# A change to a kernel

A Trainium2 kernel in Tile for eight cores. Each change is traced through the code before it is run; then its result is given, and at the end why.

## The inputs

From the reference program:

~~~python
D_MODEL = 1024
BATCH = 1
SEQ = 256
DEPTH = 1
DEC_BATCH = 1
DEC_SEQ = 2048
PAST_LEN = 128
GLA_HEADS = 4
GLA_WIDTH = D_MODEL // 2
GLA_DV = GLA_WIDTH // GLA_HEADS
GLA_DK = GLA_DV // 2
GLA_KWIDTH = GLA_HEADS * GLA_DK
GLA_GATE_RANK = 16
GLA_GATE_TAU = 16.0
GLA_CHUNK = 64
SGU_HEADS = 4
SGU_WIDTH = D_MODEL // 4
SGU_HEAD_DIM = SGU_WIDTH // SGU_HEADS
SGU_CHUNK = 128
POOL_WINDOWS = (2, 4, 8, 16)
POOL_GROUPS = len(POOL_WINDOWS)
POOL_WIDTH = D_MODEL // 4
POOL_GROUP_DIM = POOL_WIDTH // POOL_GROUPS
MIX_WIDTH = GLA_WIDTH + SGU_WIDTH + POOL_WIDTH
D_FF = ((8 * D_MODEL // 3 + 127) // 128) * 128
EPS = 1e-6
IN_PARTS = (GLA_KWIDTH, GLA_KWIDTH, GLA_WIDTH, GLA_WIDTH, 2 * GLA_GATE_RANK,
            SGU_WIDTH, SGU_WIDTH, POOL_WIDTH)
IN_WIDTH = sum(IN_PARTS)
IN_SPLITS = tuple(int(s) for s in np.cumsum(IN_PARTS)[:-1])
kernel_name = "hybrid_gla_sgu_pool_encoder"
_first_inputs = setup_float32
_narrow_inputs = setup_float32
~~~

The reference program's inputs, by name, type and shape, before any split over the cores:

~~~text
x_prompt: bfloat16 [1, 256, 1024]
x_sample: bfloat16 [1, 2048, 1024]
norm1_g: bfloat16 [1, 1024]
w_in: bfloat16 [1, 1024, 2336]
gla_gate_w2: bfloat16 [1, 2, 16, 256]
gla_gate_b: bfloat16 [1, 2, 256]
gla_norm_g: bfloat16 [1, 512]
sgu_ln_g: bfloat16 [1, 256]
sgu_ln_b: bfloat16 [1, 256]
sgu_w: bfloat16 [1, 4, 128, 128]
sgu_b: bfloat16 [1, 4, 128]
pool_w: bfloat16 [1, 4, 64, 64]
pool_scale: bfloat16 [1, 256]
w_o: bfloat16 [1, 1024, 1024]
norm2_g: bfloat16 [1, 1024]
w_ffn_in: bfloat16 [1, 1024, 5632]
conv_w: bfloat16 [1, 3, 2816]
conv_b: bfloat16 [1, 2816]
w_ffn_out: bfloat16 [1, 2816, 1024]
norm_f: bfloat16 [1024]
~~~

## The kernel

This version passes the check below. Parts that the changes do not touch are left out, as marked.

~~~python
import numpy as np
import ml_dtypes
import concourse.bass as bass
from concourse import libnrt, mybir
from concourse.kernels.custom_comms.mesh import (
    tile_mesh_allgather_device,
    tile_mesh_alltoall_device,
)
RG = [list(range(8))]
BF = mybir.dt.bfloat16
F32 = mybir.dt.float32
AF = mybir.ActivationFunctionType
OP = mybir.AluOpType
EPS = 1e-6
NT = 290
SB_ROW = 110
def input_shard_spec():
    return {}
def _consts():
    j = np.arange(128)[:, None]
    i = np.arange(128)[None, :]
    f = np.float32
# ... lines 23 to 48 left out
def _table():
    t = np.zeros((8, 128, 36), np.float32)
    for r in range(8):
        t[r, :, 0:8] = r > 0
        t[r, :, 8:16] = r < 7
        t[r, :, 16:24] = r > 0
        t[r, :, 24:32] = r < 7
        t[r, :, 32:36] = [r > 0, r < 7, r > 0, r < 7]
    return t
BW = 288 + 136 + 136
# ... lines 59 to 62 left out
            def m(src, t0, n, size):
                tt = t0 + np.arange(n)[None, :]
                ss = np.asarray(src)[:, None]
                lo, hi = np.maximum(tt - h, 0), np.minimum(tt + h, size)
                return ((ss >= lo) & (ss < hi)) / (hi - lo) - (ss == tt)
# ... lines 68 to 77 left out
def kernel(tc, ins, outs):
    nc = tc.nc
    V, S, G, T = nc.vector, nc.scalar, nc.gpsimd, nc.tensor
    x_p, x_s = ins["x_prompt"][0], ins["x_sample"][0]
    carr, coff = _consts()
    cdram = nc.inline_tensor(carr, name="ctab")
    tdram = nc.inline_tensor(_table(), name="rtab")
    bdram = nc.inline_tensor(_bands(), name="btab")
    PE, ACT, DVE = mybir.EngineType.PE, mybir.EngineType.Activation, mybir.EngineType.DVE
    from contextlib import ExitStack
    with ExitStack() as es:
# ... lines 89 to 91 left out
        def ps(shape, dt=F32, name="ps"):
            return pp.tile(shape, dt, tag="ps", name=name)
# ... lines 94 to 96 left out
        xs = cp.tile([128, 2, 1024], BF, name="xs")
        xm = cp.tile([128, 1024], BF, name="xm")
        xh = mp.tile([32, 1024], BF, name="xh")
        xc = mp.tile([128, 1024], BF, name="xc")
        cb = cp.tile([128, carr.shape[1]], BF, name="cb")
        tab = cp.tile([128, 36], F32, name="tab")
        bands = mp.tile([128, 4, BW], BF, name="bands")
        wz = cp.tile([128, 512], BF, name="wz")
        stg1 = mp.tile([128, 128], BF, name="stg1")
        stg = mp.tile([128, 128], BF, name="stg")
        eps = cp.tile([128, 1], F32, name="eps")
        w2a = mp.tile([33, 512], BF, name="w2a")
        lrT = mp.tile([33, 384], BF, name="lrT")
        hT = mp.tile([128, 8, 512], BF, name="hT")
        KD = mp.tile([128, 2, 2, 384], BF, name="KD")
        QP = mp.tile([128, 3, 2, 2, 2, 128], BF, name="QP")
        Vt = mp.tile([128, 3, 512], BF, name="Vt")
        SS = mp.tile([128, 8, 128], BF, name="SS")
# ... lines 115 to 118 left out
        V.memset(eps[:], EPS)
        V.memset(lrT[0:32, :], 0.0)
        V.memset(lrT[32:33, :], 1.0)
        V.memset(stg[:], 0.0)
        V.memset(xm[32:64, :], 0.0)
        V.memset(xm[64:128, :], 0.0)
        V.memset(KD[:, :, :, 288:384], 0.0)
        V.memset(hT[:, :, 320:384], 0.0)
        V.memset(SS[:, 0, 0:64], 0.0)
        V.memset(SS[:, 7, 64:128], 0.0)
        S.dma_start(out=stg1[0:8, :], in_=ins["norm1_g"][0].rearrange("(a b) -> a b", b=128))
        r_sp = nc.sync.partition_id()
        nc.sync.dma_start(out=xm[0:32, :], in_=x_p[bass.ds(r_sp * 32, 32), :])
        for t in range(2):
            nc.sync.dma_start(
                out=xs[:, t, :], in_=x_s[bass.ds(r_sp * 256 + t * 128, 128), :]
            )
        nc.sync.dma_start(out=cb[:], in_=cdram[:, :])
        r_g = nc.gpsimd.partition_id()
        r_v = nc.vector.partition_id()
        G.dma_start(out=xh[0:8, :], in_=x_s[bass.ds((r_g * 256 + 2040) % 2048, 8), :])
        G.dma_start(out=xh[8:16, :], in_=x_s[bass.ds((r_g * 256 + 256) % 2048, 8), :])
        G.dma_start(out=xh[16:24, :], in_=x_p[bass.ds((r_g * 32 + 248) % 256, 8), :])
        G.dma_start(out=xh[24:32, :], in_=x_p[bass.ds((r_g * 32 + 32) % 256, 8), :])
        G.memset(QP[:].rearrange("p a b c d e -> p (a b c d e)"), 0.0)
        G.memset(Vt[32:64, 2, :], 0.0)
        G.memset(Vt[64:128, 2, :], 0.0)
# ... lines 146 to 150 left out
        def wpiece(name):
            return wp.tile([128, 2048], BF, tag="w", name=name)
        def wload_cols(src, c0, name, gate=None):
            t = wpiece(name)
            v = t[:].rearrange("p (k n) -> p k n", k=8)
            d = nc.sync.dma_start(out=v, in_=src[:, :, c0 : c0 + 256])
            if gate is not None:
                after(d, gate)
            if src is w_1:
                n = len(ffn_loads)
                after(d, 1 if n < 11 else 2)
                ffn_loads.append(d)
            return v
        def wload_rows(src, k0, name, gate=None):
            t = wpiece(name)
            v = t[:].rearrange("p (k n) -> p k n", k=2)
            d = nc.sync.dma_start(out=v, in_=src[:, k0 : k0 + 2, :])
            if gate is not None:
                after(d, gate)
            return v
        wlr = mp.tile([128, 8, 32], BF, name="wlr")
        nc.sync.dma_start(out=wlr[:], in_=w_in[:, :, 1536:1568])
        for d in range(2):
            nc.sync.dma_start(
                out=w2a[16 * d : 16 * d + 16, 256 * d : 256 * d + 256],
                in_=ins["gla_gate_w2"][0, d],
            )
        nc.sync.dma_start(
            out=w2a[32:33, :],
            in_=ins["gla_gate_b"][:, :, :].rearrange("a d k -> a (d k)"),
        )
        nc.sync.dma_start(out=xc[:], in_=x_p[bass.ds((r_sp // 4) * 128, 128), :])
        wk = wload_cols(w_in, 256, "wk")
        wv = [wload_cols(w_in, 512, "wv0"), wload_cols(w_in, 768, "wv1")]
        wq = wload_cols(w_in, 0, "wq")
        wg = [wload_cols(w_in, 1024, "wg0"), wload_cols(w_in, 1280, "wg1")]
        wsr = mp.tile([128, 4, 128], BF, name="wsr")
        nc.sync.dma_start(out=wsr[:], in_=ins["sgu_w"][0].rearrange("h t s -> t h s"))
        wvs = wload_cols(w_in, 1824, "wvs")
        wxp = wload_cols(w_in, 2080, "wxp")
        wu = wload_cols(w_in, 1568, "wu")
        lnp = mp.tile([128, 2, 256], BF, name="lnp")
        pwr = mp.tile([128, 2, 64], BF, name="pwr")
        for src, out in ((ins["sgu_ln_g"], 0), (ins["sgu_ln_b"], 1)):
            nc.sync.dma_start(out=lnp[:, out, :], in_=src[:, :].partition_broadcast(128).rearrange("p a n -> p (a n)"))
        nc.sync.dma_start(out=pwr[:], in_=ins["pool_w"][0].rearrange("(q g) c d -> (g c) q d", g=2))
        nc.sync.dma_start(out=tab[:], in_=tdram[bass.ds(r_sp, 1), :, :].rearrange("a p n -> p (a n)"))
        nc.sync.dma_start(out=bands[:], in_=bdram[bass.ds(r_sp, 1), :, :].rearrange("a p (w n) -> p (a w) n", w=4))
        wo = [None] * 4
        def after(d, g):
            tc.add_manual_dep(
                d.ins,
                gates_[g].ins.name,
                mybir.DependencyInfo(mybir.DependencyClass.Sync, mybir.DependencyReason.DATA),
                reason="keep the queue free for the exchanges",
            )
        rows = {}
        n = 0
        for nm, src, cnt in (
            ("gng", ins["gla_norm_g"][0], 4),
            ("psc", ins["pool_scale"][0], 2),
            ("g2", ins["norm2_g"][0], 8),
            ("cbias", ins["conv_b"][0], 22),
            ("gf", ins["norm_f"][:], 8),
        ):
            G.dma_start(out=stg[n : n + cnt, :], in_=src.rearrange("(a b) -> a b", b=128))
            rows[nm] = n
            n += cnt
        G.dma_start(
            out=stg[n : n + 66, :],
            in_=ins["conv_w"][0].rearrange("t (a b) -> (t a) b", b=128),
        )
        rows["cw"] = n
        n += 66
        assert n == SB_ROW
        G.dma_start(out=stg[n : n + 4, :], in_=ins["sgu_b"][0])
        pwb = mp.tile([128, 2, 128], BF, name="pwb")
        G.memset(pwb[:], 0.0)
        MIX = cp.tile([128, 8, NT], BF, name="MIX")
        G.memset(MIX[:, :, 256:258], 0.0)
        def C(k):
            a, b = coff[k]
            return cb[:, a:b]
        ident, ones = C("id"), C("one")
        mo = tc.manual_schedule(engines={PE, ACT, DVE})
        mo.__enter__()
        def warm(n, cols=512):
            p = ps([128, 512])
            for _ in range(n):
                T.matmul(p[:, 0:cols], wz[:, 0:128], wz[:, 0:cols], start=True, stop=True)
        ss1 = cp.tile([128, 5], F32, name="ss1")
        rs1 = cp.tile([128, 5], F32, name="rs1")
        xn = mp.tile([128, 5, 1024], BF, name="xn")
        srcs = [xs[:, 0, :], xs[:, 1, :], xm[:], xc[:], xh[:]]
        def rstd(out, in_, tmp):
            S.activation(tmp, in_, AF.Ln, bias=eps[0 : in_.shape[0]])
            S.activation(out, tmp, AF.Exp, scale=-0.5)
        def norm1_sq(t, act=True):
            junk = sp.tile([128, 1024], BF, tag="junk", name="junk")
            s = srcs[t]
            n = s.shape[0]
            if act:
                S.activation(junk[0:n], s, AF.Square, scale=1.0 / 32, accum_out=ss1[0:n, t : t + 1])
            else:
                V.tensor_tensor_reduce(junk[0:n], s, s, 1.0 / 1024, 0.0, OP.mult, OP.add, ss1[0:n, t : t + 1])
        def norm1_rs(t):
            n = srcs[t].shape[0]
            lt = sp.tile([128, 1], F32, tag="lt", bufs=5, name="lt")
            rstd(rs1[0:n, t : t + 1], ss1[0:n, t : t + 1], lt[0:n])
        def norm1_xn(t):
            n = srcs[t].shape[0]
            V.tensor_scalar(xn[0:n, t, :], srcs[t], rs1[0:n, t : t + 1], None, OP.mult)
        warm(4)
        norm1_sq(2)
        norm1_sq(0)
        norm1_rs(0)
        norm1_rs(2)
        norm1_sq(1, False)
        norm1_xn(0)
        norm1_rs(1)
        norm1_xn(1)
        norm1_xn(2)
        warm(9)
        pst1 = ps([128, 128], BF)
        T.transpose(pst1[:], stg1[:], ident)
        vec1 = cp.tile([128, 8], F32, name="vec1")
        warm(2)
        pt4 = [ps([128, 2, 2, 128], BF) for _ in range(4)]
        ptm = ps([128, 8, 128], BF)
        def xT(t):
            for k in range(8):
                T.transpose(pt4[k // 2][:, k % 2, t, :], xn[:, t, 128 * k : 128 * k + 128], ident)
        xT(0)
        xT(1)
        for k in range(8):
            T.transpose(ptm[:, k, :], xn[:, 2, 128 * k : 128 * k + 128], ident)
        warm(3)
        V.tensor_copy(vec1[:], pst1[:, 0:8])
        def hev(k, act):
            src = pt4[k // 2][:, k % 2].rearrange("p a b -> p (a b)")
            if act:
                S.activation(hT[:, k, 0:256], src, AF.Copy, scale=vec1[:, k : k + 1])
            else:
                V.tensor_scalar(hT[:, k, 0:256], src, vec1[:, k : k + 1], None, OP.mult)
        for k in (4, 5, 6, 7):
            hev(k, True)
        for k in (0, 1, 2, 3):
            hev(k, False)
        V.tensor_tensor(
            hT[:, :, 256:288],
            ptm[:, :, 0:32],
            vec1[:].unsqueeze(2).to_broadcast([128, 8, 32]),
            OP.mult,
        )
        p = ps([32, 288])
        for i, k in enumerate((0, 4, 1, 5, 2, 6, 3, 7)):
            T.matmul(p[:], wlr[:, k, :], hT[:, k, 0:288], start=i == 0, stop=i == 7)
        kT = mp.tile([128, 2, 288], BF, name="kT")
        qT = mp.tile([128, 2, 288], BF, name="qT")
        def featmm(w, c0, n0=0, n1=288):
            p = ps([128, n1 - n0])
            for k in range(8):
                T.matmul(p[:], w[:, k, c0 : c0 + 128], hT[:, k, n0:n1], start=k == 0, stop=k == 7)
            return p
        norm1_sq(3, False)
        S.copy(lrT[0:32, 0:288], p[:])
        norm1_rs(3)
        norm1_xn(3)
        LA = mp.tile([128, 3, 512], BF, name="LA")
        pk0 = ps([128, 288])
        for k in range(4):
            T.matmul(pk0[:], wk[:, k, 0:128], hT[:, k, 0:288], start=k == 0, stop=False)
        zz, na = [], []
        for c in range(3):
            z = ps([128, 512])
            T.matmul(z[:], lrT[:, 128 * c : 128 * c + 128], w2a[:], start=True, stop=True)
            zz.append(z)
            na.append(sp.tile([128, 512], F32, tag="na", bufs=3, name="na"))
        for c in range(2):
            S.activation(na[c][:], zz[c][:], AF.Abs)
        V.tensor_scalar(na[2][:], zz[2][:], 0.0, None, OP.max)
        V.scalar_tensor_tensor(na[2][:], na[2][:], 2.0, zz[2][:], OP.mult, OP.subtract)
        def ze(c):
            S.activation(na[c][:], na[c][:], AF.Exp, scale=-1.0)
        def zl(c):
            S.activation(na[c][:], na[c][:], AF.Ln, bias=1.0)
        def zo(c):
            V.scalar_tensor_tensor(LA[:, c, :], zz[c][:], 0.0, na[c][:], OP.min, OP.subtract)
        for k in range(4, 8):
            T.matmul(pk0[:], wk[:, k, 0:128], hT[:, k, 0:288], start=False, stop=k == 7)
        ze(0)
        ze(1)
# ... lines 343 to 350 left out
        def vmm(c):
            n = 128 if c < 2 else 32
            p = ps([n, 512])
            for k in range(8):
                for hf in range(2):
                    T.matmul(
                        p[:, 256 * hf : 256 * hf + 256],
                        hT[:, k, 128 * c : 128 * c + n],
                        wv[hf][:, k, :],
                        start=(k == 0 and hf == 0),
# ... lines 361 to 364 left out
        def vev(c, p):
            n = 128 if c < 2 else 32
            S.copy(Vt[0:n, c, :], p[:])
        pv0 = vmm(0)
        zo(1)
        zo(2)
        E1 = mp.tile([128, 3, 2, 2, 128], BF, name="E1")
        E2 = mp.tile([128, 3, 2, 2, 128], BF, name="E2")
        XE = mp.tile([128, 3, 2, 2, 4], F32, name="XE")
        px = ps([128, 3, 4, 4])
        g4s = []
        for c in range(3):
            n = 128 if c < 2 else 32
            pg = ps([128, 4, n])
            for d in range(2):
# ... lines 380 to 394 left out
        def e1(c):
            g4, n = g4s[c]
            S.activation(E1[:, c, :, :, 0:n], g4, AF.Exp)
        KTM = mp.tile([128, 3, 4, 128], BF, name="KTM")
        KVs = mp.tile([128, 2, 4, 128], F32, name="KVs")
        SB = mp.tile([128, 8, 144], BF, name="SB")
        DS = cp.tile([128, 2, 2, 2], F32, name="DS")
        DH = cp.tile([128, 2, 8], BF, name="DH")
        DM = cp.tile([128, 2, 2], F32, name="DM")
        KVm = mp.tile([128, 2, 2, 128], F32, name="KVm")
        def span(c):
            return (128 * c, 128 * c + 128) if c < 2 else (256, 288)
        def kd(c):
            a, b = span(c)
            V.tensor_tensor(
                KD[:, :, :, a:b],
                kT[:, :, a:b].unsqueeze(1).to_broadcast([128, 2, 2, b - a]),
                E2[:, c, :, :, 0 : b - a],
                OP.mult,
            )
        def kt(c, cp_):
            pt = ps([128, 4, 128], BF)
            for dp in range(4):
                T.transpose(pt[:, dp, :], KD[:, dp // 2, dp % 2, 128 * c : 128 * c + 128], ident)
            cp_(KTM[:, c], pt[:])
# ... lines 420 to 446 left out
        def qp(c, hh):
            a, b = span(c)
            hs = slice(64 * hh, 64 * hh + 64)
            V.tensor_tensor(
                QP[hs, c, :, :, hh, 0 : b - a],
                qT[hs, :, a:b].unsqueeze(1).to_broadcast([64, 2, 2, b - a]),
                E1[hs, c, :, :, 0 : b - a],
                OP.mult,
            )
# ... lines 456 to 471 left out
        def sbd(d):
            first, last = (0, 1) if d == 0 else (1, 0)
            for q in range(2):
                dp = 2 * d + q
                V.scalar_tensor_tensor(
                    SB[:, :, d * 64 + q * 16 : d * 64 + q * 16 + 16],
                    KVs[:, first, dp, :].rearrange("p (r e) -> p r e", e=16),
                    XE[:, last, d, q, 0:1],
                    KVs[:, last, dp, :].rearrange("p (r e) -> p r e", e=16),
                    OP.mult,
                    OP.add,
                )
# ... lines 484 to 499 left out
        RB = mp.tile([128, 8, 144], BF, name="RB")
# ... lines 501 to 524 left out
        S.activation(qT[:, 1, :], pq1[:], AF.Copy, scale=0.125)
        def vc(nm, i):
            return vec[:, rows[nm] + i : rows[nm] + i + 1]
        DF = cp.tile([128, 8, 8], F32, name="DF")
        RBv, RBf, SSv = RB[:], DF[:], SS[:]
        def cap(v, off, dims):
            return bass.AP(v.tensor, v.offset + off, [list(v.ap[0])] + dims)
        def kvap(s):
            return cap(RBv, s * 144, [[(7 - 2 * s) * 144 + 64, 2], [1, 64]])
        hstate = []
        def horner(s):
            cur = sp.tile([128, 2, 4, 16], F32, tag="T", bufs=8, name="Tst")
# ... lines 537 to 540 left out
            else:
                tm = sp.tile([128, 2, 4, 16], F32, tag="Tm", name="Tm")
# ... lines 543 to 550 left out
        def horner_all():
            for s in range(7):
                yield from horner(s)
        hz = horner_all()
        def hstep(n=1):
            for _ in range(n):
                next(hz, None)
        gv = mp.tile([128, 3, 256], F32, name="gv")
        XPt = mp.tile([128, 3, 256], BF, name="XPt")
        gu = mp.tile([128, 2, 288], BF, name="gu")
        SG = mp.tile([128, 4, 288], BF, name="SG")
        bst = mp.tile([128, 3, 6], F32, name="bst")
        mv = mp.tile([128, 3, 2], F32, name="mv")
        AM = mp.tile([128, 2, 2, 2, 2, 128], BF, name="AM")
        AMp = mp.tile([128, 2, 2, 2, 32], BF, name="AMp")
        mfb = cb[:, coff["mf"][0] : coff["mb"][1]].rearrange("p (d i) -> p d i", d=2)
        def vsxp(c):
            p = ps([128, 2, 256])
            for j, w in enumerate((wvs, wxp)):
                a = 384 if c == 2 and j == 0 else 128 * c
                for k in range(8):
                    T.matmul(p[:, j, :], hT[:, k, a : a + 128], w[:, k, :], start=(k == 0 and j == 0), stop=k == 7, skip_group_check=True)
            S.activation(gv[:, c, :], p[:, 0, :], AF.Gelu_apprx_tanh)
            S.copy(XPt[:, c, :], p[:, 1, :])
        def bn(c):
            V.bn_stats(bst[:, c, :], gv[:, c, :])
        def bn2(c):
            V.bn_aggr(mv[:, c, :], bst[:, c, :])
        def gvn(c):
            V.scalar_tensor_tensor(gv[:, c, :], gv[:, c, :], mv[:, c, 0:1], lnp[:, 0, :], OP.subtract, OP.mult)
        scp = {}
        def score(c, q):
            p = ps([128, 2, 2, 128])
            for d in range(2):
                T.matmul(p[:, d], KD[:, d, q, 128 * c : 128 * c + 128], QP[:, c, d, q], start=True, stop=True)
            scp[c, q] = p
        def amask(c, q, d):
            V.tensor_tensor(AM[:, c, q, d], scp[c, q][:, d], mfb[:, d].unsqueeze(1).to_broadcast([128, 2, 128]), OP.mult)
        WST = mp.tile([128, 4, 128], BF, name="WST")
        WSP = mp.tile([128, 4, 32], BF, name="WSP")
        stgp = mp.tile([128, 32], BF, name="stgp")
        vec = cp.tile([128, 128], F32, name="vec")
        for m in range(4):
            p = featmm(wg[m // 2], 128 * (m % 2))
            S.activation(SG[:, m, :], p[:], AF.Silu)
        V.tensor_tensor(hT[:, :, 288:320], ph[:], vec1[:].unsqueeze(2).to_broadcast([128, 8, 32]), OP.mult)
        hstep(1)
        wo[2] = wload_rows(w_o, 4, "wo2", 0)
        wo[3] = wload_rows(w_o, 6, "wo3", 0)
        S.copy(WST[:], pw[:])
        hstep(20)
        SR = mp.tile([128, 8, 128], BF, name="SR")
# ... lines 603 to 629 left out
        SP = mp.tile([128, 3, 2, 2, 128], BF, name="SP")
        def srv(d, seg, q):
            o = d * 64 + seg * 32 + q * 16
            return SR[:, :, o : o + 16]
        for d in range(2):
            first = (0, 1)[d]
            for q in range(2):
                sp_i = S.activation(
                    SP[:, first, d, q, :].rearrange("p (r e) -> p r e", e=16), srv(d, 0, q), AF.Copy, scale=XE[:, first, d, q, 1:2]
                )
                G.tensor_scalar(
                    SP[:, 2, d, q, :].rearrange("p (r e) -> p r e", e=16), srv(d, 1, q), XE[:, 2, d, q, 1:2], None, OP.mult
                )
        AS, ASp = AM[:, :, :, 0], AMp[:, 0]
        for c in range(2):
            for q in range(2):
                G.tensor_tensor(AS[:, c, q], AM[:, c, q, 0], AM[:, c, q, 1], OP.add)
        G.tensor_tensor(
            ASp.rearrange("p q h i -> p (q h i)"),
            AMp[:, 0].rearrange("p q h i -> p (q h i)"),
            AMp[:, 1].rearrange("p q h i -> p (q h i)"),
            OP.add,
        )
        vsxp(1)
        vsxp(2)
        def umm(m):
            p = featmm(wu, 128 * m)
            S.activation(gu[:, m, :], p[:], AF.Gelu_apprx_tanh)
        umm(0)
        pdp = []
        PD = mp.tile([128, 2, 288], BF, name="PD")
        for m in range(2):
            p = ps([128, 288])
            for hf in range(2):
                w = 2 * m + hf
                hs = slice(64 * hf, 64 * hf + 64)
                xw = [XPt[:, c, 64 * w : 64 * w + 64] for c in range(3)]
                T.matmul(p[hs, :], xw[2], bands[:, w, 0:288], start=True, stop=False, skip_group_check=True)
                T.matmul(p[hs, 0:136], xw[0], bands[:, w, 288:424], start=False, stop=False, skip_group_check=True)
                T.matmul(p[hs, 120:256], xw[1], bands[:, w, 424:560], start=False, stop=True, skip_group_check=True)
            pdp.append(p)
        umm(1)
        pst = ps([128, 128], BF)
        T.transpose(pst[:], stg[:], ident)
        for d in range(2):
            last = (1, 0)[d]
            for q in range(2):
                V.scalar_tensor_tensor(
                    SP[:, last, d, q, :].rearrange("p (r e) -> p r e", e=16),
                    srv(d, 0, q),
                    DM[:, d, q : q + 1],
                    KVm[:, d, q, :].rearrange("p (r e) -> p r e", e=16),
                    OP.mult,
                    OP.add,
                )
        gates_.append(sp_i)
        for g in range(2):
            b = 64 * g
            G.tensor_copy(pwb[b : b + 64, :, b : b + 64], pwr[b : b + 64])
        wo[0] = wload_rows(w_o, 0, "wo0", 1)
        wo[1] = wload_rows(w_o, 2, "wo1", 1)
        V.tensor_copy(WSP[:], WST[:, :, bass.ds((r_v % 4) * 32, 32)])
        V.tensor_copy(stgp[:], stg[:, bass.ds((r_v % 4) * 32, 32)])
        for c in range(3):
            bn(c)
            bn2(c)
            gvn(c)
        for m in range(2):
            V.tensor_copy(PD[:, m, :], pdp[m][:])
        V.tensor_copy(vec[:], pst[:])
        for m in range(4):
            V.tensor_scalar(SG[:, m, :], SG[:, m, :], vc("gng", m), None, OP.mult)
        S.preload_act_table_set("natural_log_exp_and_others")
        rl = cp.tile([128, 3], F32, name="rl")
        lt3 = cp.tile([128, 3], F32, name="lt3")
        rstd(rl[:], mv[:, :, 1], lt3[:])
        VH = cp.tile([128, 3, 256], BF, name="VH")
        for m in range(2):
            p = ps([128, 288])
            T.matmul(p[:], pwb[:, m, :], PD[:, m, :], start=True, stop=True)
            V.tensor_scalar(MIX[:, 6 + m, 0:256], p[:, 0:256], vc("psc", m), None, OP.mult)
            V.tensor_scalar(MIX[:, 6 + m, 258:290], p[:, 256:288], vc("psc", m), None, OP.mult)
        for c in range(3):
            V.scalar_tensor_tensor(VH[:, c, :], gv[:, c, :], rl[:, c : c + 1], lnp[:, 1, :], OP.mult, OP.add)
        OPn = ps([128, 4, 32])
        Os = [ps([128, 2, 256]) for _ in range(2)]
        for q in range(2):
            o = Os[q]
            for c in range(2):
                cs = slice(128 * c, 128 * c + 128)
                for hh in range(2):
                    h = 2 * q + hh
                    T.matmul(o[:, hh, cs], Vt[:, c, 128 * h : 128 * h + 128], AS[:, c, q, hh, :], start=(c == 0 and hh == 0), stop=False, skip_group_check=True)
        for q in range(2):
            for hh in range(2):
                h = 2 * q + hh
                T.matmul(OPn[:, h, :], Vt[:, 2, 128 * h : 128 * h + 128], ASp[:, q, hh, :], start=h == 0, stop=False, skip_group_check=True)
        for q in range(2):
            for c in range(2):
                cs = slice(128 * c, 128 * c + 128)
                for d in range(2):
                    T.matmul(Os[q][:, :, cs], SP[:, c, d, q, :], QP[:, c, d, q], start=False, stop=(d == 1), skip_group_check=True)
        for q in range(2):
            for d in range(2):
                T.matmul(OPn[:, 2 * q : 2 * q + 2, :], SP[:, 2, d, q, :], QP[:, 2, d, q, :, 0:32], start=False, stop=(d == 1), skip_group_check=True)
        parts = [
            (Os[0], 512, 0, 2, MIX[:, 0:2, 0:256], slice(0, 256), "na"),
            (Os[1], 512, 2, 2, MIX[:, 2:4, 0:256], slice(0, 256), "na"),
            (OPn, 128, 0, 4, MIX[:, 0:4, 258:290], slice(256, 288), "rop"),
        ]
        NPRE = 4
        wops = []
        def wo_p1(m):
            ms = slice(128 * m, 128 * m + 128)
            p = ps([128, NT])
            for i, k in enumerate((6, 7)):
                T.matmul(p[:], wo[k // 2][:, k % 2, ms], MIX[:, k, :], start=i == 0, stop=False, skip_group_check=True)
            T.matmul(p[:, 0:128], xs[:, 0, ms], ident, start=False, stop=False, skip_group_check=True)
            T.matmul(p[:, 128:256], xs[:, 1, ms], ident, start=False, stop=False, skip_group_check=True)
            T.matmul(p[:, 258:290], xm[:, ms], ident[:, 0:32], start=False, stop=False, skip_group_check=True)
            wops.append(p)
        def wo_p2(m):
            ms = slice(128 * m, 128 * m + 128)
            for k in (4, 5):
                T.matmul(wops[m][:], wo[k // 2][:, k % 2, ms], MIX[:, k, :], start=False, stop=False, skip_group_check=True)
        sqo, psso, oy = [], [], []
        for o, n, h0, nh, _, cols, nm in parts:
            sq = sp.tile([128, n], BF, tag="osq" + nm, name="osq")
            S.activation(sq[:], o[:].rearrange("p h i -> p (h i)"), AF.Square, scale=128**-0.5)
            sqo.append(sq)
        def sgu(q):
            p = ps([128, 288])
            for c in range(3):
                a, b = span(c)
                T.matmul(p[:, a:b], C(f"sel{q}"), stg[:] if c < 2 else stgp[:], start=c == 0, stop=False, skip_group_check=True)
            for hh in range(2):
                h = 2 * q + hh
                hs = slice(64 * hh, 64 * hh + 64)
                for c in range(3):
                    a, b = span(c)
                    T.matmul(
                        p[hs, a:b],
                        VH[:, c, 64 * h : 64 * h + 64],
                        WST[:, h, :] if c < 2 else WSP[:, h, :],
                        start=False,
                        stop=True,
                        skip_group_check=True,
                    )
            V.tensor_tensor(MIX[:, 4 + q, 0:256], p[:, 0:256], gu[:, q, 0:256], OP.mult)
            V.tensor_tensor(MIX[:, 4 + q, 258:290], p[:, 256:288], gu[:, q, 256:288], OP.mult)
        def pss_(i):
            n = parts[i][1]
            pss = ps([128, n])
            T.matmul(pss[:], ones, sqo[i][:], start=True, stop=True)
            psso.append(pss)
        def oy_(i):
            o, n, h0, nh, _, cols, nm = parts[i]
            y = sp.tile([128, n], BF, tag="oy" + nm, name="oy")
            V.tensor_tensor(y[:].rearrange("p (h i) -> p h i", h=nh), o[:], SG[:, h0 : h0 + nh, cols], OP.mult)
            oy.append(y)
        los = []
        def ln_(i):
            n = parts[i][1]
            lo_ = sp.tile([128, n], F32, tag="l" + parts[i][6], name="lo")
            S.activation(lo_[:], psso[i][:], AF.Ln, bias=eps[:])
            los.append(lo_)
        def ex_(i):
            _, n, h0, nh, dst, cols, nm = parts[i]
            ro = sp.tile([128, n], BF, tag=nm, bufs=3 if n == 512 else 2, name="ro")
            S.activation(ro[:], los[i][:], AF.Exp, scale=-0.5)
            V.tensor_tensor(dst, oy[i][:].rearrange("p (h i) -> p h i", h=nh), ro[:].rearrange("p (h i) -> p h i", h=nh), OP.mult)
# ... lines 801 to 826 left out
        x1 = fp.tile([128, 8, NT], F32, name="x1")
        H2u = fp.tile([128, 8, NT], BF, name="H2u")
        H2a = fp.tile([128, 8, 292], BF, name="H2a")
        R2 = cp.tile([128, 292], F32, name="R2")
# ... lines 831 to 834 left out
        for m in range(8):
# ... lines 836 to 842 left out
            sq = sp.tile([128, NT], BF, tag="sq2", bufs=4, name="sq2")
# ... lines 844 to 852 left out
            if m in (1, 3, 5):
                sq = sp.tile([128, NT], BF, tag="sqp", bufs=3, name="sqp")
# ... lines 855 to 858 left out
        def pss_end():
            for i in (6, 7):
                T.matmul(pss[:], ones, sqs[i][:], start=False, stop=i == 7)
        ACTS = fp.tile([128, 22, NT], BF, name="ACTS")
        UP = fp.tile([128, 22, NT], BF, name="UP")
        LEAD = 6
        wup, wa = {}, {}
        def do_up(f):
            if f % 2 == 0:
                wup[f // 2] = wload_cols(w_1, 2816 + 128 * f, f"wup{f}")
            p = ps([128, NT])
            for k in range(8):
                T.matmul(p[:], wup[f // 2][:, k, 128 * (f % 2) : 128 * (f % 2) + 128], H2u[:, k, :], start=k == 0, stop=k == 7)
                if f == 0 and k == 3:
                    pss_end()
            if f:
                V.tensor_tensor(UP[:, f, :], p[:], R2[:, 1:291], OP.mult)
            return p
        conv = {}
        def do_a(f):
            if f % 2 == 0 and f // 2 not in wa:
                wa[f // 2] = wload_cols(w_1, 128 * f, f"wa{f}")
            p = ps([128, 292])
            for k in range(8):
                T.matmul(p[:], wa[f // 2][:, k, 128 * (f % 2) : 128 * (f % 2) + 128], H2a[:, k, :], start=k == 0, stop=k == 7)
            a = sp.tile([128, 292], BF, tag="fa", name="fa")
            V.tensor_tensor(a[:], p[:], R2[:], OP.mult)
            t = sp.tile([128, NT], F32, tag="ft", name="ft")
            S.activation(t[:], a[:, 1:291], AF.Identity, bias=vc("cbias", f), scale=vc("cw", 22 + f))
            conv[f] = a, t
        def do_s(f):
            a, t = conv[f]
            V.scalar_tensor_tensor(t[:], a[:, 0:290], vc("cw", f), t[:], OP.mult, OP.add)
            V.scalar_tensor_tensor(t[:], a[:, 2:292], vc("cw", 44 + f), t[:], OP.mult, OP.add)
            s = sp.tile([128, NT], BF, tag="fs", name="fs")
            S.activation(s[:], t[:], AF.Silu)
            (V if f > 19 else G).tensor_tensor(ACTS[:, f, :], s[:], UP[:, f, :], OP.mult)
        pu = do_up(0)
        lt2 = fp.tile([128, NT], F32, name="lt2")
        S.activation(lt2[:], pss[:], AF.Ln, bias=eps[:])
        S.activation(R2[:, 1:257], lt2[:, 0:256], AF.Exp, scale=-0.5)
        S.activation(R2[:, 259:291], lt2[:, 258:290], AF.Exp, scale=-0.5)
        ED = fp.tile([128, 8, 4], BF, name="ED")
        for e, col in enumerate((0, 255, 258, 289)):
            V.tensor_scalar(ED[:, :, e], H2u[:, :, col], R2[:, col + 1 : col + 2], None, OP.mult)
        V.tensor_tensor(UP[:, 0, :], pu[:], R2[:, 1:291], OP.mult)
        ER = fp.tile([128, 8, 32], BF, name="ER")
# ... lines 906 to 912 left out
        for col, dr, e in ((0, 7, 1), (257, 1, 0), (258, 7, 3), (291, 1, 2)):
            er_i = V.tensor_copy(
                H2a[:, :, col : col + 1].rearrange("p k a -> p a k"),
                ER[:, bass.ds((r_v + dr) % 8, 1), :].rearrange("p a (k e) -> p a k e", e=4)[:, :, :, e],
            )
        gates_.append(er_i)
        for f in range(4, LEAD):
            do_up(f)
        def do_f(f):
            do_a(f)
            if f:
                do_s(f - 1)
            if f + LEAD < 22:
                do_up(f + LEAD)
        for f in range(22 - LEAD):
            do_f(f)
        for f in range(22 - LEAD, 22):
            if f % 2 == 0:
                wa[f // 2] = wload_cols(w_1, 128 * f, f"wa{f}")
        w2t = [wload_rows(w_2, 2 * i, f"w2_{i}") for i in range(11)]
        GR = ((0, 128), (128, 194), (194, 242), (242, 290))
        ots = []
        psm = ps([128, 4])
        def w2_mm(P, off, m, gi, ks):
            g0, g1 = GR[gi]
            for k in ks:
                T.matmul(
                    P[:, off, :],
                    w2t[k // 2][:, k % 2, 128 * m : 128 * m + 128],
                    ACTS[:, k, g0:g1],
                    start=(k == 0 and off == 0),
                    stop=k == 21,
                    skip_group_check=True,
                )
        def w2_post(gi, m, p, pT):
            n = GR[gi][1] - GR[gi][0]
            x2 = sp.tile([128, n], F32, tag="x2", bufs=4, name="x2")
            V.tensor_tensor(x2[:], p, x1[:, m, GR[gi][0] : GR[gi][1]], OP.add)
            if gi < 2:
                xg = sp.tile([128, n], BF, tag="xg", bufs=8, name="xg")[:]
                sq = sp.tile([128, n], BF, tag="sqf", bufs=6, name="sqf")[:]
            else:
                xg, sq = XC[:, 0, m % 4], XC[:, 1, m % 4]
            V.tensor_scalar(xg[:, 0:n], x2[:], vc("gf", m), None, OP.mult)
            S.activation(sq[:, 0:n], x2[:], AF.Square, scale=1.0 / 32)
            return gi, m, xg, sq, pT
        nfin = [0, 0, 0, 0]
        def w2_fin(gi, m, xg, sq, pT):
            first, last = nfin[gi] == 0, nfin[gi] == 7
            nfin[gi] += 1
            n = GR[gi][1] - GR[gi][0]
            w = 128 if gi >= 2 else n
            T.matmul(psm[0:w, gi : gi + 1], sq, ones[:, 0:1], start=first, stop=last, skip_group_check=True)
            if len(pT) == 1:
                T.transpose(pT[0][:, 128 * m : 128 * m + 128], xg, ident)
            else:
                T.transpose(pT[m // 4][:, 128 * (m % 4) : 128 * (m % 4) + 128], xg, ident)
            if last:
                lt = sp.tile([128, 1], F32, tag="lt", name="ltf")
                rs = sp.tile([128, 1], F32, tag="rsf", name="rsf")
                rstd(rs[0:n], psm[0:n, gi : gi + 1], lt[0:n])
                ot = fp.tile([n, 1024], BF, name=f"ot{gi}")
                if len(pT) == 1:
                    post_ot.append((ot, pT[0], rs, n))
                else:
                    V.tensor_scalar(ot[:, 0:512], pT[0][0:n, :], rs[0:n], None, OP.mult)
                    S.activation(ot[:, 512:1024], pT[1][0:n, :], AF.Copy, scale=rs[0:n])
                ots.append(ot)
        pend, post_ot = [], []
        XC = fp.tile([128, 2, 4, 128], BF, name="XC")
        G.memset(XC[:].rearrange("p a b c -> p (a b c)"), 0.0)
        def half(i, h):
            ot, p, rs, n = post_ot[i]
            c = slice(512 * h, 512 * h + 512)
            S.activation(ot[:, c], p[0:n, c], AF.Copy, scale=rs[0:n])
        def fin(n):
            for _ in range(n):
                if pend:
                    w2_fin(*pend.pop(0))
        PA = [ps([128, 4, 128]) for _ in range(2)]
        def mm_a(m, k0, k1):
            w2_mm(PA[m % 2], m // 2, m, 0, range(k0, k1))
        K1, K2 = 12, 19
        for i, f in enumerate(range(22 - LEAD, 22)):
            do_f(f)
            mm_a(i, 0, K1)
        do_s(21)
        S.preload_act_table_set("natural_log_exp_and_others")
        pT0 = [ps([128, 1024], BF)]
        for m in range(LEAD, 8):
            mm_a(m, 0, K1)
        for m in range(6):
            mm_a(m, K1, K2)
        def post_a(m):
            pend.append(w2_post(0, m, PA[m % 2][:, m // 2, :], pT0))
        PB = [ps([128, 4, 66]) for _ in range(2)]
        pT1 = [ps([66, 1024], BF)]
        def mm_b(m):
            w2_mm(PB[m % 2], m // 2, m, 1, range(22))
        def post_b(m):
            pend.append(w2_post(1, m, PB[m % 2][:, m // 2, :], pT1))
        for m, k in ((0, K2), (7, K1), (6, K1), (1, K2), (2, K2)):
            mm_a(m, k, 22)
            post_a(m)
        fin(2)
        mm_b(0)
        fin(3)
        for m in (3, 4):
            mm_a(m, K2, 22)
            post_a(m)
        post_b(0)
        mm_b(1)
        mm_a(5, K2, 22)
        post_a(5)
        pend.sort(key=lambda e: e[0])
        fin(2)
        post_b(1)
        mm_b(2)
        fin(1)
        post_b(2)
        mm_b(3)
        fin(2)
        half(0, 0)
        half(0, 1)
        post_b(3)
        mm_b(4)
        fin(1)
        post_b(4)
        for m in range(5, 8):
            mm_b(m)
            fin(1)
            post_b(m)
        for gi in (2, 3):
            PC = [ps([128, 4, 48]) for _ in range(2)]
            pT2 = [ps([128, 1024], BF)] if gi == 2 else [ps([128, 512], BF) for _ in range(2)]
            for m in range(8):
                w2_mm(PC[m % 2], m // 2, m, gi, range(22))
                fin((1, 1, 0, 1, 1, 1, 2, 1)[m])
                if m in (2, 3):
                    half(gi - 1, m - 2)
                pend.append(w2_post(gi, m, PC[m % 2][:, m // 2, :], pT2))
        fin(2)
        assert not pend
        mo.__exit__(None, None, None)
        ev = [fp.tile([n, 8, 1024], BF, name=f"ev{i}") for i, n in enumerate((128, 114, 48))]
        evs = [ev[0][:], ev[1][0:66], ev[1][66:114], ev[2][:]]
        o_p, o_s = outs[0][0], outs[1][0]
        with tc.collective(replica_groups=RG, shared_outs=[e[:] for e in ev], sems=8) as cc:
            for arm in tc.SwitchCoreId([mybir.EngineType.Pool], n=256):
                rank = arm.logical % 8
                def phys(r):
                    return libnrt.logical_to_physical_core_id(arm.logical - rank + r, arm.node_id_4, trn_type="TRN2")
                pa = libnrt.PhysicalAddress.from_phys(phys(0))
                def mask(r):
                    return libnrt.get_dma_mask_from_physical(phys(r), phys(0))
                for gi in range(4 if rank else 0):
                    cc.remote_dma(
                        evs[gi][:, rank, :],
                        ots[gi][:],
                        remote_sem=cc.sems[2 * gi + rank // 4],
                        pid=pa.pnc,
                        routing_id=pa.rid,
                        dma_engine_mask=mask(rank),
                    )
                if rank == 0:
                    cc.wait_entry_barrier(synchronizes=[e[:] for e in ev])
                    for gi in range(4):
                        for hf in range(2):
                            tot = sum(bin(mask(r)).count("1") for r in range(max(1, 4 * hf), 4 * hf + 4))
                            cc.wait_inc(cc.sems[2 * gi + hf], tot, acquire=[evs[gi][:, max(1, 4 * hf) : 4 * hf + 4, :]])
            with tc.If(r_sp == 0):
                osv = o_s.rearrange("(r t) d -> t r d", r=8)
                opv = o_p.rearrange("(r t) d -> t r d", r=8)
                for gi, (a, b) in enumerate(GR):
                    e = min(b, 256)
                    for h in range(3):
                        rr = (slice(0, 1), slice(1, 4), slice(4, 8))[h]
                        src = evs[gi][:, rr] if h else ots[gi][:].unsqueeze(1)
                        nc.sync.dma_start(out=osv[a:e, rr], in_=src[0 : e - a])
                        if b > 256:
                            nc.sync.dma_start(out=opv[0:32, rr], in_=src[258 - a : 290 - a])
~~~

## The check

Each version is built for the chip and then run in the instruction-level simulator with its race detector on. The run must end, and the outputs must be finite and agree with the reference within bounds. A version can fail by a data race, a semaphore race, a deadlock, NaN or inf, wrong values, a read of memory that it has not written, or a refusal by the build. The simulator fills memory that was never written with NaN and refuses most reads of bytes that still belong to an earlier tile. Tile gives a tile its slot at its first write; tiles of one tag take their slots in the order in which the code first writes them, while other ready work may be reordered; a deadlock over slots is found when the kernel is built.

## Change 1, to the kernel above

~~~diff
--- before.py
+++ after.py
@@ -128,11 +128,11 @@
         V.memset(SS[:, 7, 64:128], 0.0)
         S.dma_start(out=stg1[0:8, :], in_=ins["norm1_g"][0].rearrange("(a b) -> a b", b=128))
         r_sp = nc.sync.partition_id()
-        nc.sync.dma_start(out=xm[0:32, :], in_=x_p[bass.ds(r_sp * 32, 32), :])
         for t in range(2):
             nc.sync.dma_start(
                 out=xs[:, t, :], in_=x_s[bass.ds(r_sp * 256 + t * 128, 128), :]
             )
+        nc.sync.dma_start(out=xm[0:32, :], in_=x_p[bass.ds(r_sp * 32, 32), :])
         nc.sync.dma_start(out=cb[:], in_=cdram[:, :])
         r_g = nc.gpsimd.partition_id()
         r_v = nc.vector.partition_id()
@@ -261,15 +261,13 @@
             n = srcs[t].shape[0]
             V.tensor_scalar(xn[0:n, t, :], srcs[t], rs1[0:n, t : t + 1], None, OP.mult)
         warm(4)
-        norm1_sq(2)
         norm1_sq(0)
         norm1_rs(0)
-        norm1_rs(2)
         norm1_sq(1, False)
         norm1_xn(0)
         norm1_rs(1)
         norm1_xn(1)
-        norm1_xn(2)
+        norm1_sq(2)
         warm(9)
         pst1 = ps([128, 128], BF)
         T.transpose(pst1[:], stg1[:], ident)
@@ -282,9 +280,7 @@
                 T.transpose(pt4[k // 2][:, k % 2, t, :], xn[:, t, 128 * k : 128 * k + 128], ident)
         xT(0)
         xT(1)
-        for k in range(8):
-            T.transpose(ptm[:, k, :], xn[:, 2, 128 * k : 128 * k + 128], ident)
-        warm(3)
+        warm(4)
         V.tensor_copy(vec1[:], pst1[:, 0:8])
         def hev(k, act):
             src = pt4[k // 2][:, k % 2].rearrange("p a b -> p (a b)")
@@ -294,17 +290,28 @@
                 V.tensor_scalar(hT[:, k, 0:256], src, vec1[:, k : k + 1], None, OP.mult)
         for k in (4, 5, 6, 7):
             hev(k, True)
-        for k in (0, 1, 2, 3):
-            hev(k, False)
+            if k == 5:
+                norm1_rs(2)
+        hev(0, False)
+        hev(1, False)
+        norm1_xn(2)
+        for k in range(8):
+            T.transpose(ptm[:, k, :], xn[:, 2, 128 * k : 128 * k + 128], ident)
+        warm(1)
+        hev(2, False)
+        hev(3, False)
         V.tensor_tensor(
             hT[:, :, 256:288],
             ptm[:, :, 0:32],
             vec1[:].unsqueeze(2).to_broadcast([128, 8, 32]),
             OP.mult,
         )
-        p = ps([32, 288])
+        p = ps([32, 256])
         for i, k in enumerate((0, 4, 1, 5, 2, 6, 3, 7)):
-            T.matmul(p[:], wlr[:, k, :], hT[:, k, 0:288], start=i == 0, stop=i == 7)
+            T.matmul(p[:], wlr[:, k, :], hT[:, k, 0:256], start=i == 0, stop=i == 7)
+        plm = ps([32, 32])
+        for k in range(8):
+            T.matmul(plm[:], wlr[:, k, :], hT[:, k, 256:288], start=k == 0, stop=k == 7)
         kT = mp.tile([128, 2, 288], BF, name="kT")
         qT = mp.tile([128, 2, 288], BF, name="qT")
         def featmm(w, c0, n0=0, n1=288):
@@ -313,7 +320,8 @@
                 T.matmul(p[:], w[:, k, c0 : c0 + 128], hT[:, k, n0:n1], start=k == 0, stop=k == 7)
             return p
         norm1_sq(3, False)
-        S.copy(lrT[0:32, 0:288], p[:])
+        S.copy(lrT[0:32, 0:256], p[:])
+        S.copy(lrT[0:32, 256:288], plm[:])
         norm1_rs(3)
         norm1_xn(3)
         LA = mp.tile([128, 3, 512], BF, name="LA")
@@ -650,12 +658,15 @@
             AMp[:, 1].rearrange("p q h i -> p (q h i)"),
             OP.add,
         )
+        pst = ps([128, 128], BF)
+        T.transpose(pst[:], stg[:], ident)
         vsxp(1)
         vsxp(2)
         def umm(m):
             p = featmm(wu, 128 * m)
             S.activation(gu[:, m, :], p[:], AF.Gelu_apprx_tanh)
         umm(0)
+        umm(1)
         pdp = []
         PD = mp.tile([128, 2, 288], BF, name="PD")
         for m in range(2):
@@ -668,9 +679,6 @@
                 T.matmul(p[hs, 0:136], xw[0], bands[:, w, 288:424], start=False, stop=False, skip_group_check=True)
                 T.matmul(p[hs, 120:256], xw[1], bands[:, w, 424:560], start=False, stop=True, skip_group_check=True)
             pdp.append(p)
-        umm(1)
-        pst = ps([128, 128], BF)
-        T.transpose(pst[:], stg[:], ident)
         for d in range(2):
             last = (1, 0)[d]
             for q in range(2):
@@ -689,28 +697,21 @@
         wo[0] = wload_rows(w_o, 0, "wo0", 1)
         wo[1] = wload_rows(w_o, 2, "wo1", 1)
         V.tensor_copy(WSP[:], WST[:, :, bass.ds((r_v % 4) * 32, 32)])
+        V.tensor_copy(vec[:], pst[:])
         V.tensor_copy(stgp[:], stg[:, bass.ds((r_v % 4) * 32, 32)])
         for c in range(3):
             bn(c)
             bn2(c)
             gvn(c)
+        for m in range(4):
+            V.tensor_scalar(SG[:, m, :], SG[:, m, :], vc("gng", m), None, OP.mult)
         for m in range(2):
             V.tensor_copy(PD[:, m, :], pdp[m][:])
-        V.tensor_copy(vec[:], pst[:])
-        for m in range(4):
-            V.tensor_scalar(SG[:, m, :], SG[:, m, :], vc("gng", m), None, OP.mult)
         S.preload_act_table_set("natural_log_exp_and_others")
         rl = cp.tile([128, 3], F32, name="rl")
         lt3 = cp.tile([128, 3], F32, name="lt3")
         rstd(rl[:], mv[:, :, 1], lt3[:])
         VH = cp.tile([128, 3, 256], BF, name="VH")
-        for m in range(2):
-            p = ps([128, 288])
-            T.matmul(p[:], pwb[:, m, :], PD[:, m, :], start=True, stop=True)
-            V.tensor_scalar(MIX[:, 6 + m, 0:256], p[:, 0:256], vc("psc", m), None, OP.mult)
-            V.tensor_scalar(MIX[:, 6 + m, 258:290], p[:, 256:288], vc("psc", m), None, OP.mult)
-        for c in range(3):
-            V.scalar_tensor_tensor(VH[:, c, :], gv[:, c, :], rl[:, c : c + 1], lnp[:, 1, :], OP.mult, OP.add)
         OPn = ps([128, 4, 32])
         Os = [ps([128, 2, 256]) for _ in range(2)]
         for q in range(2):
@@ -724,6 +725,13 @@
             for hh in range(2):
                 h = 2 * q + hh
                 T.matmul(OPn[:, h, :], Vt[:, 2, 128 * h : 128 * h + 128], ASp[:, q, hh, :], start=h == 0, stop=False, skip_group_check=True)
+        for m in range(2):
+            p = ps([128, 288])
+            T.matmul(p[:], pwb[:, m, :], PD[:, m, :], start=True, stop=True)
+            V.tensor_scalar(MIX[:, 6 + m, 0:256], p[:, 0:256], vc("psc", m), None, OP.mult)
+            V.tensor_scalar(MIX[:, 6 + m, 258:290], p[:, 256:288], vc("psc", m), None, OP.mult)
+        for c in range(3):
+            V.scalar_tensor_tensor(VH[:, c, :], gv[:, c, :], rl[:, c : c + 1], lnp[:, 1, :], OP.mult, OP.add)
         for q in range(2):
             for c in range(2):
                 cs = slice(128 * c, 128 * c + 128)
@@ -930,7 +938,7 @@
             if f % 2 == 0:
                 wa[f // 2] = wload_cols(w_1, 128 * f, f"wa{f}")
         w2t = [wload_rows(w_2, 2 * i, f"w2_{i}") for i in range(11)]
-        GR = ((0, 128), (128, 194), (194, 242), (242, 290))
+        GR = ((162, 290), (96, 162), (48, 96), (0, 48))
         ots = []
         psm = ps([128, 4])
         def w2_mm(P, off, m, gi, ks):
@@ -966,7 +974,7 @@
             if len(pT) == 1:
                 T.transpose(pT[0][:, 128 * m : 128 * m + 128], xg, ident)
             else:
-                T.transpose(pT[m // 4][:, 128 * (m % 4) : 128 * (m % 4) + 128], xg, ident)
+                T.transpose(pT[m // 5][:, 128 * (m % 5) : 128 * (m % 5) + 128], xg, ident)
             if last:
                 lt = sp.tile([128, 1], F32, tag="lt", name="ltf")
                 rs = sp.tile([128, 1], F32, tag="rsf", name="rsf")
@@ -975,8 +983,8 @@
                 if len(pT) == 1:
                     post_ot.append((ot, pT[0], rs, n))
                 else:
-                    V.tensor_scalar(ot[:, 0:512], pT[0][0:n, :], rs[0:n], None, OP.mult)
-                    S.activation(ot[:, 512:1024], pT[1][0:n, :], AF.Copy, scale=rs[0:n])
+                    V.tensor_scalar(ot[:, 0:640], pT[0][0:n, :], rs[0:n], None, OP.mult)
+                    S.activation(ot[:, 640:1024], pT[1][0:n, :], AF.Copy, scale=rs[0:n])
                 ots.append(ot)
         pend, post_ot = [], []
         XC = fp.tile([128, 2, 4, 128], BF, name="XC")
@@ -1011,23 +1019,25 @@
             w2_mm(PB[m % 2], m // 2, m, 1, range(22))
         def post_b(m):
             pend.append(w2_post(1, m, PB[m % 2][:, m // 2, :], pT1))
-        for m, k in ((0, K2), (7, K1), (6, K1), (1, K2), (2, K2)):
+        for m, k in ((0, K2), (7, K1), (6, K1), (1, K2)):
             mm_a(m, k, 22)
             post_a(m)
+        mm_b(0)
         fin(2)
-        mm_b(0)
-        fin(3)
-        for m in (3, 4):
+        for m in (2, 3):
             mm_a(m, K2, 22)
             post_a(m)
+        fin(2)
         post_b(0)
         mm_b(1)
-        mm_a(5, K2, 22)
-        post_a(5)
+        for m in (4, 5):
+            mm_a(m, K2, 22)
+            post_a(m)
         pend.sort(key=lambda e: e[0])
         fin(2)
         post_b(1)
         mm_b(2)
+        fin(1)
         fin(1)
         post_b(2)
         mm_b(3)
@@ -1044,7 +1054,7 @@
             post_b(m)
         for gi in (2, 3):
             PC = [ps([128, 4, 48]) for _ in range(2)]
-            pT2 = [ps([128, 1024], BF)] if gi == 2 else [ps([128, 512], BF) for _ in range(2)]
+            pT2 = [ps([128, 1024], BF)] if gi == 2 else [ps([128, n], BF) for n in (640, 384)]
             for m in range(8):
                 w2_mm(PC[m % 2], m // 2, m, gi, range(22))
                 fin((1, 1, 0, 1, 1, 1, 2, 1)[m])
~~~

### Trace

1. Hunks in order.
   - The `xm` load moves behind the two `xs` loads on the sync queue.
   - `norm1_sq(2)` moves behind `norm1_xn(1)`, with `norm1_rs(2)` and `norm1_xn(2)` later still. The `ptm` transposes move between `hev(1, False)` and `hev(2, False)`.
   - The low-rank product splits into `p` [32, 256] and `plm` [32, 32], with two copies into `lrT`.
   - `pst` moves ahead of `vsxp(1)` and `umm(1)` ahead of `pdp`. The `vec` copy and the `SG` scaling come earlier.
   - The `pwb` products and `VH` move behind the first `Os`/`OPn` matmuls.
   - `GR` is reversed to (162,290), (96,162), (48,96), (0,48). The last group's `pT` splits 640/384, and the tail's `mm_a`/`mm_b`/`fin`/`post` order changes.

2. Load order. `xm[0:32, :]` has one writing DMA and `xm[32:128]` two memsets. The reader `norm1_sq(2)` depends on these tracked writes, so moving the DMA changes only its arrival time.

3. Does the chain for tile 2 still write before it reads?
   - ACT order: Square(0), Ln/Exp(0), Ln/Exp(1), Square(2) into `ss1[:, 2:3]`, hev 4, hev 5, `norm1_rs(2)`, hev 6, hev 7.
   - DVE order: square(1), xn(0), xn(1), `vec1` copy, hev 0, hev 1, `norm1_xn(2)`, hev 2, hev 3, then the `hT[:, :, 256:288]` product.
   - PE order: xT(0), xT(1), warm(4), the eight `ptm` transposes, warm(1), `p`, `plm`.
   - `rs1` column 2 precedes `norm1_xn(2)`, which precedes the transposes, which precede the `hT` product.

4. Could that interleaving be a cycle? PE at `ptm` waits for DVE's `norm1_xn(2)`. DVE before it needs `pst1` and `pt4`, which PE wrote earlier, and ACT's `rs1`. ACT before it needs `vec1` and `pt4`. No edge leads back to PE work after `ptm`, so no cycle is present.

5. PSUM slots here. The bufs of `pp` are in left-out lines, but the memory has eight banks. At warm(4) the live tiles are `pst1`, four `pt4` and a warm tile; `ptm` is first written after that. `pst1` goes with the `vec1` copy, which precedes `norm1_xn(2)` and so `ptm`. At `ptm` at most four `pt4`, a warm tile and `ptm` are needed. By `plm`, a full `p` has required every `hev`. Then `plm`, `p`, `pk0` and three `zz` make six, and the two copies that free `p` and `plm` wait on nothing from `zz`.

6. Low-rank split. `p` is complete over eight k for columns 0:256. `plm` starts at k=0 and stops at k=7 for columns 256:288, in its own tile and so its own bank; `start` on one cannot clear the other's written bits, the Trainium skill's PSUM page giving the zero region as the output's bank. The copies cover `lrT[0:32, 0:288]`; 288:384 keeps its memset zero and row 32 its ones. The `z` matmul for c=2 reads 256:384, all written. The left-out lines after `ze(1)` cannot be checked for the old `p`.

7. `pst` and `vec`. The transpose reads `stg`, memset and then filled by DMAs through row 114. DVE now does WSP, `vec` copy, stgp, bn, `SG` scaling, PD copies. `vc("gng", m)` reads `vec` after its copy and `vc("psc", m)` later still. The left-out region before cannot be the first reader of `vec`, since its only printed writer already came after that region.

8. Is there a slot deadlock with the `pwb` products behind `Os`? Live at that point: `pst`, `pdp` twice, `Os` twice, `OPn`, and a `p`: seven at most, plus passing `umm` tiles that ACT's Gelu frees. If `Os` had to wait for a bank, DVE's `vec` and PD copies would free three without needing anything from `Os`, `OPn` or `pwb`. `VH` needs `rl`, which ACT computes from `mv` before it reaches the `osq` Squares. No ring forms.

9. Accumulation across the insertion. `Os[q]` starts only at c=0, hh=0 and `OPn` at h=0; the `pwb` matmul's `start=True` hits another tile's bank. Later `SP` products with `start=False` add onto bits still set. `MIX` 6 and 7 are written before `wo_p1`, and `VH` before `sgu`, in program order.

10. Row map of the new `GR`. Widths are 128, 66, 48, 48 as before, so `evs`, `PB`, `PC` and `XC` fit. The output loop:
   - gi=0: a=162, e=256 stores `osv[162:256]` from src[0:94], and `opv[0:32]` from src[258-162:290-162] = src[96:128].
   - gi=1: 96:162 from 66 rows. gi=2: 48:96. gi=3: 0:48.
   - The union is 0:256 plus the 32 prompt rows. The two pad columns 256:258 land in rows 94 and 95 of group 0, which no store reads.

11. Are all `mm_a` pieces still present? m=0..5 get 0:12 in the loop and 12:19 after it; m=6 and 7 get 0:12. The finishing list is 0, 7, 6, 1, then 2, 3, then 4, 5, each to 22. Off 0 of each PA bank still begins first, so `start` clears before the other offsets add.

12. `pend` by hand.
   - Posts a0, a7, a6, a1: four. fin(2) leaves a6, a1. Posts a2, a3: four. fin(2) leaves a2, a3.
   - b0, a4, a5 give five; the sort gives a2, a3, a4, a5, b0. fin(2) leaves a4, a5, b0. b1 is appended.
   - fin(1) twice takes a4, a5: eight A entries, so `post_ot[0]` exists. Left: b0, b1, as in the old order.
   - b2, fin(2), then half(0, 0): its entry exists. b3, fin(1), b4; m=5..7 end with b6, b7.
   - In gi=2, m=0 and m=1 take b6 and b7, so `half(1, 0)` at m=2 finds `post_ot[1]`. The fin counts sum to eight, leaving two for gi=3, whose m=2 finds `post_ot[2]`. The final fin(2) empties the list.

13. `psm` shares one bank over four columns, and `start=first` clears the written bits of all four columns on the quadrants that it touches. Would an open group lose its partial sum? A finishes before b0's first product, b7 before c0, and c7 before gi=3's first entry, so no group is open at a clear.

14. Rotating tiles. `sqf` has six and `xg` eight; at most five entries are pending, counting the newest. Banks in the tail: `psm`, PA twice, `pT0`, PB twice, `pT1` are seven. Writing PB[0] before `pT0` only swaps their first writes. For gi=3: `psm`, old `pT2`, two old PC, two new PC, two `pT2` are eight, and the old ones are released by adds and halves that precede any need beyond eight.

15. 640/384 split. m//5 is 0 for m=0..4 (columns 0..640) and 1 for m=5..7 (0..384). 640 bf16 is 1280 bytes, under the 2 KiB bank. `ot[:, 0:640]` and `ot[:, 640:1024]` match the tile widths; the comprehension's `n` stays inside it.

16. Weighing. No fault was met. The riskiest new access is the shared-bank `psm` clear under the reordered `fin` calls, closed by `pend.sort(key=lambda e: e[0])` with the two `fin(1)` calls taking a4 and a5. Remaining doubt rests on bank pressure around `Os` and on left-out lines. The forecast is a pass.

Verdict before the run: it passes the check (chance of passing: 88 in 100).

### Result

The version passed the check.

## Why change 1 passed

A near version produced NaN or inf:

~~~text
concourse.bass_interp.WorkerFailure: Worker process crashed during simulation: 1 (exit code 1), 2 (exit code 1), 3 (exit code 1), 4 (exit code 1), 5 (exit code 1), 6 (exit code 1), 7 (exit code 1), 8 (exit code 1)
Worker 1 raised bass_rust.NonfiniteError: ps_247 has 32768 nan elements, 100%
(The other workers' errors are in this exception's `raised`, and on stderr.)
~~~

From that version to this one:

~~~diff
--- before.py
+++ after.py
@@ -282,7 +282,4 @@
         xT(1)
         warm(4)
-        for k in range(8):
-            T.transpose(ptm[:, k, :], xn[:, 2, 128 * k : 128 * k + 128], ident)
-        warm(1)
         V.tensor_copy(vec1[:], pst1[:, 0:8])
         def hev(k, act):
@@ -299,4 +296,7 @@
         hev(1, False)
         norm1_xn(2)
+        for k in range(8):
+            T.transpose(ptm[:, k, :], xn[:, 2, 128 * k : 128 * k + 128], ident)
+        warm(1)
         hev(2, False)
         hev(3, False)
~~~

The easiest break was tile 2's moved chain. Tile takes dependencies from the order in which the code writes the accesses, so `T.transpose(ptm[:, k, :], xn[:, 2, 128 * k : 128 * k + 128], ident)` must stand after `norm1_xn(2)`, the only printed writer of `xn[:, 2, :]`. Here it does: `hev(1, False)`, `norm1_xn(2)`, the eight transposes, `hev(2, False)`. DVE reaches `norm1_xn(2)` needing the `xs` and `xm` loads, earlier PE results and ACT's `norm1_rs` calls, none of which needs the moved transposes, so moving the transposes behind it closes no cycle.

The near version has the same transposes before the `vec1` copy, ahead of `norm1_xn(2)`. They then read a part of `xn` that no instruction has yet written, which the simulator holds as NaN, and the later write orders nothing before them. The message counts 32768 NaN elements in `ps_247`. The product that fills `hT[:, :, 256:288]` reads `ptm[:, :, 0:32]`, which is 128 x 8 x 32 = 32768. A `hev` read of 256 columns also covers 32768, but its `pt4` holds transposes of `xn` tiles 0 and 1, which were written before. So `ps_247` is likely `ptm`, caught at that read; the message does not name the instruction. The NaN fill is a stated simulator rule; the ordering comes from the code and Tile's tracking.

On a chip. No chip run of this version is shown, and a pass in the simulator leaves that open.

The trace in hindsight. Step 3 decided it: "`norm1_xn(2)`, which precedes the transposes", the very order that the near version breaks; step 4 rightly finds no cycle from it. One false number: step 7 says `stg` is "filled by DMAs through row 114". The counts 4, 2, 8, 22, 8 and 66 make 110, and four `sgu_b` rows end at row 113. Step 14 leaves out `psm`: its first write stands in the same `fin(2)` as that of `pT0`, so `PB[0]` is now first written before both. Step 16 names the `psm` clear as riskiest, while the near run failed through the read of unwritten `xn` that step 3 had closed.

The pass settles the build and slot doubts of steps 5, 8 and 14, for the simulator. Step 5 does not know `bufs` of `pp`, and the calls of `wo_p1` and `sgu` that step 9 names are in left-out lines, though both are defined below the writes and so can only be called after them.

To carry over. When a producer such as `norm1_xn(2)` is moved later in a Tile kernel, check that every reader of its bytes, here the `ptm` transposes, also stands after it in the code, and that the new order closes no cycle between engines.
